# A change to a kernel

A Trainium2 kernel in raw Bass. Each change is traced through the code before it is run; then its result is given, and at the end why.

## The inputs

From the reference program:

~~~python
D_MODEL = 1024
BATCH = 1
SEQ = 512
DEPTH = 1
D_MIX = 2 * D_MODEL
D_ATT = D_MIX // 2
ATT_HEAD_DIM = 64
ATT_HEADS = D_ATT // ATT_HEAD_DIM
ATT_STEPS = 128
DILATIONS = (1, 4, 16)
D_SSM = D_MIX - D_ATT
SSM_HEAD_DIM = 64
SSM_HEADS = D_SSM // SSM_HEAD_DIM
SSM_GROUPS = 2
SSM_STATE = 128
CONV_WIDTH = 4
CHUNK = 128
D_CONV = D_SSM + 2 * SSM_GROUPS * SSM_STATE
D_IN_PROJ = 4 * D_ATT + D_SSM + D_CONV + SSM_HEADS
SPLITS = (D_ATT, 2 * D_ATT, 3 * D_ATT, 4 * D_ATT, 4 * D_ATT + D_SSM, 4 * D_ATT + D_SSM + D_CONV)
NORM_EPS = 1e-5
N_MIXERS = 2
EPS = 1e-6
GDN_QK_HEADS = 8
GDN_V_HEADS = 16
GDN_HEAD_DIM = 128
GDN_CONV = 4
GDN_CHUNK = 64
GDN_QK_W = GDN_QK_HEADS * GDN_HEAD_DIM
GDN_V_W = GDN_V_HEADS * GDN_HEAD_DIM
GDN_CONV_W = 2 * GDN_QK_W + GDN_V_W
GDN_IN = GDN_CONV_W + GDN_V_W + 2 * GDN_V_HEADS
NSA_HEADS = 16
NSA_GROUPS = 4
NSA_HPG = NSA_HEADS // NSA_GROUPS
NSA_HEAD_DIM = 64
NSA_CMP_LEN = 32
NSA_CMP_STRIDE = 16
NSA_SLC_LEN = 64
NSA_TOP_K = 8
def setup_inputs(seed=0):
    out = dict(first_inputs(seed))
    for name, value in second_inputs(seed + 1).items():
        if name != "x":
            out[name + "_2"] = value
    return out
def setup_inputs(seed=0):
    import zlib
    import numpy as np
    out = dict(_drawn_inputs(seed))
    spreads = {}
    factors = {'conv_b': 3.586, 'ada_b_2': 5.19, 'gdn_norm_w_2': 3.151}
    for name, (base, spread) in spreads.items():
        noise = np.random.default_rng([zlib.crc32(name.encode()), seed]).standard_normal(out[name].shape)
        drawn = base * np.exp(spread * noise) if base else spread * noise
        out[name] = jnp.asarray(drawn.astype(out[name].dtype))
    for name, factor in factors.items():
        out[name] = (out[name] * factor).astype(out[name].dtype)
    return out
~~~

## The kernel

This version passes the check below. Parts that the changes do not touch are left out, as marked.

~~~python
from contextlib import ExitStack
import numpy as np
import concourse.bass as bass
from concourse import mybir
F32 = mybir.dt.float32
F32R = mybir.dt.float32r
ALU = mybir.AluOpType
ACT = mybir.ActivationFunctionType
P = 128
SEQ, D_MODEL = 512, 1024
TT = SEQ // P
KT = D_MODEL // P
HALF = KT // 2
COLS = 512
ATT_HEADS, HD = 16, 64
SSM_HEADS, SSM_GROUPS = 16, 2
# ... lines 17 to 25 left out
EPS1 = 1e-5
QK_HEADS, V_HEADS = 8, 16
D_CONV2 = 4096
D_Z2 = V_HEADS * P
MOD_COLS = 1536
EPS2 = 1e-6
# ... lines 32 to 49 left out
class Phase(ExitStack):
    used = []
    def __init__(self, nc, name):
        super().__init__()
        self.nc, self.name = nc, name
# ... lines 55 to 66 left out
    def sb(self, name, shape, dt=F32):
        return self.enter_context(self.nc.sbuf_tensor(f"{self.name}_{name}", shape, dt))
    def psum(self, name, shape, dt=F32):
        return self.enter_context(self.nc.psum_tensor(f"{self.name}_{name}", shape, dt))
    def sem(self, name):
        s = self.enter_context(self.nc.semaphore(f"{self.name}_{name}"))
        Phase.used.append(s.num)
        return s
class Own:
    def __init__(self, eng, sem, base=0):
        self.eng, self.sem, self.n, self.base = eng, sem, 0, base
    def did(self, ins):
        ins.then_inc(self.sem, 1)
        self.n += 1
        return self.n
    def wait(self, n=None):
        self.eng.wait_ge(self.sem, self.base + (self.n if n is None else n))
# ... lines 84 to 87 left out
def build(nc, a):
    ctx = ExitStack()
    with ctx:
        def sb(name, shape, dt=F32, c=ctx):
            return c.enter_context(nc.sbuf_tensor(name, shape, dt))
        masks = sb("masks", [P, 4, P])
        small = sb("small", [P, 16 * 5])
        cond = sb("cond", [P, KT])
# ... lines 96 to 102 stand in the diff
            with ExitStack() as scans:
                xbc = sb("xbc", [P, CT1, SEQ], c=scans)
                dt = sb("dt", [P, TT, SSM_HEADS], c=scans)
# ... lines 106 to 115 stand in the diff
            qkvT = sb("qkvT", [P, D_CONV2 // P, SEQ], c=scan)
            beta = sb("beta", [P, TT, V_HEADS], c=scan)
            g = sb("g", [P, TT, V_HEADS], c=scan)
            hs = second.enter_context(ExitStack())
# ... lines 120 to 131 stand in the diff
    acc = spare[:, 2048:2048 + 2 * SEQ].rearrange("p (j t) -> p j t", j=2)
    soft = spare[:, 3072:3072 + 6 * TT * SSM_HEADS].rearrange("p (n t h) -> p n t h", n=6, t=TT)
    rows = spare[:, 3456:3456 + SEQ]
    return pre, acc, soft, rows
class ConvStream:
    def __init__(self, nc, sem, pre, acc, cw, banks, dst, bias):
        self.nc, self.pre, self.acc, self.cw, self.banks, self.dst, self.bias = nc, pre, acc, cw, banks, dst, bias
        self.pre_ready = sem("pre_ready")
        self.taps_done = sem("taps_done")
        self.conv_done = sem("conv_done")
        self.tap_step = sem("tap_step")
    def read_and_silu(self, act, b, par, banks_free):
        nc = self.nc
        for pair in range(2):
            tiles = [2 * pair + j for j in range(2)]
# ... lines 147 to 162 left out
    def sum_taps(self, dve, b):
        nc, step = self.nc, 0
        for pair in range(2):
            tiles = [2 * pair + j for j in range(2)]
            step_of = {}
            for k in range(CONV):
                for e in tiles:
                    tap = self.cw[:, bass.ds(b * 4 + e, 1), k:k + 1].rearrange("p o k -> p (o k)")
                    src = self.pre[:, e % 2, k:k + SEQ]
# ... lines 172 to 176 left out
                    else:
                        dve.wait_ge(self.tap_step, b * 12 + step_of[e])
                        ins = nc.vector.scalar_tensor_tensor(out=acc, in0=src, scalar=tap, in1=acc,
# ... lines 180 to 182 left out
                    else:
                        ins.then_inc(self.tap_step, 1)
# ... lines 185 to 208 stand in the diff
    def channels(self, pe, n, par, banks, x_hi, x_lo, banks_free):
        pe.wait_ge(banks_free, n + 1)
        for s in range(2):
            self.wait_unit(pe, s, n)
            for e in range(4):
                for kk in range(HALF):
                    k = HALF * s + kk
                    cols = slice(e * P, (e + 1) * P)
                    mm = three_products(self.nc, banks[:, 4 * par + e, :], self.hi[s][:, kk, cols],
                                        self.lo[s][:, kk, cols], x_hi[:, k, :], x_lo[:, k, :], k == 0, k == KT - 1)
            mm.then_inc(self.units_used, 1)
    def tokens(self, pe, n, par, banks, x_hi, x_lo, banks_free):
        pe.wait_ge(banks_free, n + 1)
        for s in range(2):
            self.wait_unit(pe, s, n)
            for t in range(TT):
                for kk in range(HALF):
                    k = HALF * s + kk
                    rows = slice(t * P, (t + 1) * P)
                    mm = three_products(self.nc, banks[:, 4 * par + t, :], x_hi[:, k, rows], x_lo[:, k, rows],
                                        self.hi[s][:, kk, :], self.lo[s][:, kk, :], k == 0, k == KT - 1)
            mm.then_inc(self.units_used, 1)
class StepSizes:
    def __init__(self, nc, sb, sem, soft, raw, bias_row, a_log_row, n_heads, dt, adt):
        self.nc, self.raw, self.bias_row, self.a_log_row, self.dt, self.adt = nc, raw, bias_row, a_log_row, dt, adt
        self.shape = [P, TT, n_heads]
        self.soft = soft
        self.a_exp = sb("a_exp", [P, n_heads])
        self.own_s = sem("soft_step")
        self.abs_ok = sem("abs_ok")
        self.exp_ok = sem("exp_ok")
    def start(self, dve):
        nc, x = self.nc, self.soft[:, 0]
        self.own = own = Own(dve, self.own_s)
# ... lines 243 to 250 left out
    def finish(self, dve):
        nc, own = self.nc, self.own
# ... lines 253 to 259 left out
        own.wait()
        own.did(nc.vector.tensor_tensor(z2, z, z, ALU.mult))
        own.wait()
        series = log1p_series()
        own.did(nc.vector.tensor_scalar(q, z2, series[-1], None, ALU.mult))
        for c in reversed(series[:-1]):
            own.wait()
            own.did(nc.vector.scalar_tensor_tensor(out=q, in0=q, scalar=c, in1=z2, op0=ALU.add, op1=ALU.mult))
        own.wait()
        own.did(nc.vector.scalar_tensor_tensor(out=q, in0=q, scalar=1.0, in1=z, op0=ALU.add, op1=ALU.mult))
        own.wait()
        own.did(nc.vector.tensor_scalar(q, q, 2.0, None, ALU.mult))
        own.wait()
        own.did(nc.vector.scalar_tensor_tensor(out=self.dt, in0=x, scalar=0.0, in1=q, op0=ALU.max, op1=ALU.add))
        own.wait()
# ... lines 275 to 281 stand in the diff
    N_X = B_QK + B_V
    N_Z = N_X + B_X
# ... lines 284 to 290 stand in the diff
        wdt_hi = sb("wdt_hi", [P, KT, SSM_HEADS], F32R)
        wdt_lo = sb("wdt_lo", [P, KT, SSM_HEADS], F32R)
        dt_raw = sb("dt_raw", [P, TT, SSM_HEADS])
        x_st = resid[:].rearrange("p t (k c) -> p (t k) c", c=SEQ)
        XP = 4
        KP = KT // XP
        cw = sb("cw", [P, CT1, CONV + 1])
        pre, acc, soft, rows = spare_buffers(resid)
        ps = ctx.psum("ps1", [P, 8, COLS], F32)
        banks_free = sem("banks_free")
        consts_in = sem("consts_in")
        cond_ok = sem("cond_ok")
        x_in = [sem(f"x_in{i}") for i in range(XP)]
# ... lines 304 to 310 left out
        conv = ConvStream(nc, sem, pre, acc, cw, ps, xbc, True)
        steps = StepSizes(nc, sb, sem, soft, dt_raw[:], small[:, 0:SSM_HEADS], small[:, SSM_HEADS:2 * SSM_HEADS], SSM_HEADS,
# ... lines 313 to 315 left out
        def _(sp):
            for i in range(XP):
                sp.dma_start(x_st[:, KP * i:KP * (i + 1), :], xT[:, KP * i:KP * (i + 1), :]).then_inc(x_in[i], 16)
                if i == 0:
                    with nc.allow_non_contiguous_dma(reason="16 columns of w_in"):
                        sp.dma_start(wdt[:], w_in[:, :, COL_DT:COL_DT + SSM_HEADS]).then_inc(wdt_in, 16)
# ... lines 322 to 328 stand in the diff
            sp.dma_start(cond[:], a["c"]).then_inc(consts_in, 16)
            with nc.sync.Fori(1, B_QK + B_V) as n:
                load(n, n * COLS)
# ... lines 332 to 336 left out
        def _(act):
            for i in range(XP):
                ks = slice(KP * i, KP * (i + 1))
                act.wait_ge(x_in[i], 16)
                nc.scalar.activation(x_hi[:, ks, :], x_st[:, ks, :], ACT.Copy).then_inc(x_hi_ok, 1)
# ... lines 342 to 417 left out
        def _(pe):
# ... lines 419 to 428 left out
            pe.wait_ge(consts_in, 64)
# ... lines 430 to 436 left out
            for par in range(2):
                w.tokens(pe, B_QK + par, par, ps, x_hi, x_lo, banks_free)
            for b in range(B_X):
                w.channels(pe, N_X + b, (N_X + b) % 2, ps, x_hi, x_lo, banks_free)
# ... lines 441 to 447 stand in the diff
        ident = masks[:, IDENT, :]
        q_pad = sb("q_pad", [P, 2, 2, SEQ])
# ... lines 450 to 472 left out
        valued = sem("valued")
        recip_ok = sem("recip_ok")
# ... lines 475 to 481 stand in the diff
        mod_step = sem("mod_step")
# ... lines 483 to 489 left out
        def _(sp):
            def stage_qk(j, slot):
                sp.dma_start(q_pad[0:64, slot, 0, :], qk[0:64, bass.ds(j, 1), :]).then_inc(qk_in[slot], 16)
                sp.dma_start(q_pad[64:128, slot, 1, :], qk[64:128, bass.ds(j, 1), :]).then_inc(qk_in[slot], 16)
                sp.dma_start(k_st[:, slot, :], qk[:, bass.ds(j + 8, 1), :]).then_inc(qk_in[slot], 16)
            def stage_v(j, slot):
                sp.dma_start(v_st[:, slot, :, :], tok[:, :, bass.ds(j * P, P)]).then_inc(v_in[slot], 16)
# ... lines 497 to 520 left out
        def _(pe):
# ... lines 522 to 540 left out
            def values(i, hh):
# ... lines 542 to 575 left out
            def load(k, part):
                pool.dma_start(ada[part], rows[:, bass.ds(k, 1), part * MOD_COLS:(part + 1) * MOD_COLS]
                               .rearrange("p k c -> p (k c)")).then_inc(ada_in[part], 16)
# ... lines 579 to 593 left out
        def _(dve):
# ... lines 595 to 617 left out
            def finish(i, hh):
# ... lines 619 to 622 left out
                half = (hh % 2) * HD
# ... lines 624 to 649 left out
        def _(act):
# ... lines 651 to 653 left out
            def exponentials(i, hh):
                act.wait_ge(negmax_ok, i * 4 + (hh + 1))
                for n, qt in enumerate(query_tiles()):
# ... lines 657 to 660 left out
                    nc.scalar.activation(probs[:, hh, at:at + keys], probs[:, hh, at:at + keys], ACT.Exp,
                                         bias=negmax[:, hh, qt:qt + 1],
                                         accum_out=sums[:, hh, qt:qt + 1]).then_inc(exped, 1)
            with nc.scalar.Fori(0, ITER) as i:
                for hh in range(4):
                    exponentials(i, hh)
                    part, k = hh % 2, i * 2 + hh // 2
                    act.wait_ge(ada_in[part], k * 16 + 16)
# ... lines 669 to 675 stand in the diff
        G, GW = SSM_GROUPS, HPG * HD
        ident, upper, below, ones = (masks[:, m, :] for m in (IDENT, UPPER, BELOW, ONES))
# ... lines 678 to 681 left out
        E = sb("E", [P, G, HPG, P])
# ... lines 683 to 693 left out
        ps_seg = ctx.psum("ps_seg", [P, HPG, P], F32)
# ... lines 695 to 700 stand in the diff
        c_in = [sem(f"c_in{g}") for g in range(G)]
# ... lines 702 to 709 left out
        m_ok = sem("m_ok")
# ... lines 711 to 717 stand in the diff
        y_step = sem("y_step")
        st_step = sem("st_step")
        block = ctx.enter_context(nc.Block())
# ... lines 721 to 723 left out
        def _(sp):
            def stage_ab(c, g):
                at = bass.ds(c * P, P)
                sp.dma_start(stage[:, g, 0:4, :], xbc[:, 4 * g:4 * g + 4, at]).then_inc(ab_in[g], 16)
                sp.dma_start(stage[:, g, 4:6, :], xbc[:, 8 + g:12:2, at]).then_inc(ab_in[g], 16)
            def stage_c(c, g):
                sp.dma_start(c_st[:, g, :], xbc[:, 10 + g, bass.ds(c * P, P)]).then_inc(c_in[g], 16)
# ... lines 731 to 736 stand in the diff
                    stage_ab(c, g)
# ... lines 738 to 740 left out
        def _(pe):
# ... lines 742 to 749 left out
            def ahead(c, g):
# ... lines 751 to 796 left out
        def _(act):
# ... lines 798 to 800 left out
            act.wait_ge(decays_ok, 1)
# ... lines 802 to 807 stand in the diff
                    act.wait_ge(xskip_ok, c * 2 + (g + 1))
                    act.wait_ge(xdt_ok, c * 2 + (g + 1))
                    nc.scalar.activation(xs_tok[:, g], ps_x[:], ACT.Copy).then_inc(xs_out, 1)
                    act.wait_ge(cb_made, c * 2 + (g + 1))
                    act.wait_ge(st_made, c * 2 + (g + 1))
                    nc.scalar.activation(b_tok[:, g, :], ps_c[:, 0, :], ACT.Copy).then_inc(b_out, 1)
# ... lines 814 to 819 stand in the diff
            dve.sem_inc(cb_ok, 1)
# ... lines 821 to 827 left out
            def ahead(c, g):
# ... lines 829 to 871 left out
        def _(pool):
# ... lines 873 to 875 left out
            def step(c, g):
                heads = slice(g * HPG, (g + 1) * HPG)
                pool.wait_ge(seg_made, c * 2 + (g + 1))
                pool.sem_inc(gate, 1)
# ... lines 880 to 885 left out
                pool.sem_inc(gate, 1)
# ... lines 887 to 889 left out
                pool.wait_ge(st_made, c * 2 + (g + 1))
# ... lines 891 to 901 stand in the diff
    ctx = Phase(nc, "output2" if second else "output1")
# ... lines 903 to 909 stand in the diff
        row_g = sb("row_g", [P, D_MODEL])
        row_b = sb("row_b", [P, D_MODEL])
# ... lines 912 to 918 stand in the diff
        ps_m = ctx.psum("ps_m", [P, 4, COLS], F32)
        ps_t = ctx.psum("ps_t", [P, 4, COLS], F32)
        consts_in = sem("consts_in")
        x_in = sem("x_in")
        sum_ok = sem("sum_ok")
        pool_step = sem("pool_step")
        factor_ok = sem("factor_ok")
        scaled = sem("scaled")
# ... lines 927 to 930 left out
        added = sem("added")
# ... lines 932 to 937 stand in the diff
        def _(sp):
# ... lines 939 to 952 stand in the diff
                sp.dma_start(resid[:], a["x"].rearrange("(t p) d -> p t d", p=P)).then_inc(x_in, 16)
# ... lines 954 to 961 stand in the diff
                    sp.dma_start(a["out"].rearrange("(t p) d -> p t d", p=P)[:, t, :], resid[:, t, :]).then_inc(out_s, 16)
# ... lines 963 to 965 left out
        def _(pe):
            pe.sem_inc(w.units_used, 2)
            done = 0
# ... lines 969 to 976 stand in the diff
                        tr = nc.tensor.transpose(ps_t[:, e % 4, t * P:(t + 1) * P], tokens[:, t, e * P:(e + 1) * P], ident)
# ... lines 978 to 988 left out
            for half in range(NH):
                for j in range(UNITS):
# ... lines 991 to 993 left out
                    if half == 0:
                        pe.wait_ge(m_lo_ok, HALF * (j + 1))
                    for t in range(TT):
                        if half and j == 0:
                            pe.wait_ge(added, (half - 1) * TT + t + 1)
                        for kk in range(HALF):
                            k = HALF * j + kk
                            rows = slice(t * P, (t + 1) * P)
# ... lines 1002 to 1005 left out
                    mm.then_inc(w.units_used, 1)
                    if half == 0 and j < 2:
                        turn(TURNS[j + 1])
# ... lines 1009 to 1030 stand in the diff
                high(e)
            for u in range(3, NH * UNITS):
                round_unit(u)
            for t in range(TT):
                act.wait_ge(added, (1 if second else NH) * TT + t + 1)
                nc.scalar.activation(junk[:], resid[:, t, :], ACT.Square, accum_out=row_f[:, t:t + 1])\
                    .then_inc(sum_ok, 1)
                act.wait_ge(sum_ok, (0 if second else TT) + t + 1)
        @block.gpsimd
# ... lines 1040 to 1069 stand in the diff
                                               in1=m_hi[:, e, :], op0=ALU.mult, op1=ALU.subtract).then_inc(m_lo_ok, 1)
            def wait_products(half, t):
                if t < TT - 1:
                    dve.wait_ge(acc_made, (TT - 1) * half + t + 1)
                else:
                    dve.wait_ge(w.units_used, UNITS * (half + 1) + 2)
            if second:
                junk_v = junk[:].rearrange("p (j c) -> p j c", c=P)
                nc.vector.tensor_tensor(junk_v, ident.unsqueeze(1).broadcast_to([P, KT, P]),
                                        gate_col.unsqueeze(2).broadcast_to([P, KT, P]), ALU.mult).then_inc(gate_row, 1)
# ... lines 1080 to 1099 stand in the diff
                        own.did(nc.vector.tensor_tensor(junk2[:, (t % 2) * COLS:(t % 2 + 1) * COLS], ps_m[:, t, :],
                                                        row_b[:, cols], ALU.mult))
                        own.wait()
                        nc.vector.tensor_tensor(x, x, junk2[:, (t % 2) * COLS:(t % 2 + 1) * COLS], ALU.add)\
                            .then_inc(added, 1)
                    else:
# ... lines 1106 to 1117 stand in the diff
                low(e)
            dve.wait_ge(x_in, 16)
# ... lines 1120 to 1155 stand in the diff
        cw = sb("cw", [P, D_CONV2 // P, CONV])
# ... lines 1157 to 1163 stand in the diff
        ba_out = sem("ba_out")
        zeroed = sem("zeroed")
        conv = ConvStream(nc, sem, pre, acc, cw, ps, qkvT, False)
        beta_step = sem("beta_step")
        steps = StepSizes(nc, sb, sem, soft, ba[:, :, V_HEADS:], small[:, 3 * V_HEADS:4 * V_HEADS],
                          small[:, 4 * V_HEADS:5 * V_HEADS], V_HEADS, ba[:, :, V_HEADS:], g[:])
# ... lines 1170 to 1181 stand in the diff
        @block.scalar
        def _(act):
            act.wait_ge(wba_in, 16)
            nc.scalar.activation(wba_hi[:], wba[:], ACT.Copy).then_inc(ba_split, 1)
            w.round(act, 0, 0)
            act.wait_ge(ba_made, 1)
            nc.scalar.activation(rows[0:N_BA, :], ps[0:N_BA, 7, :], ACT.Copy).then_inc(ba_out, 1)
# ... lines 1189 to 1243 left out
        def _(pe):
# ... lines 1245 to 1256 left out
            with nc.tensor.Fori(0, B_CONV // 2) as i:
                for par in range(2):
                    w.channels(pe, i * 2 + par, par, ps, h_hi, h_lo, banks_free)
# ... lines 1260 to 1266 stand in the diff
        NB, HB = 2, 4
        ident, upper, below, ones = (masks[:, m, :] for m in (IDENT, UPPER, BELOW, ONES))
# ... lines 1269 to 1292 left out
        half = sb("half", [P, 2, HB * TT])
# ... lines 1294 to 1298 left out
        S = sb("S", [P, 2, P])
        junk = sb("junk", [P, 2, P])
# ... lines 1301 to 1312 left out
        E, steps = (flat(raw[0][:])[:, s * 1024:(s + 1) * 1024].rearrange("p (m c) -> p m c", c=P) for s in range(2))
# ... lines 1314 to 1319 left out
        consts_in = sem("consts_in")
        own_p = sem("own_p")
        sums_ok, decays_ok = sem("sums_ok"), sem("decays_ok")
        own_s = sem("own_s")
# ... lines 1324 to 1347 left out
        v_made, v_out, z_made, u_ok2 = (sem(n) for n in ("v_made", "v_out", "z_made", "u_ok2"))
# ... lines 1349 to 1355 left out
        gate, gate_v = sem("gate"), sem("gate_v")
# ... lines 1357 to 1370 left out
        def _(sp):
# ... lines 1372 to 1379 left out
            with nc.sync.Fori(0, NB) as i:
# ... lines 1381 to 1390 left out
                for j in range(1, HB):
                    sp.wait_ge(vt_made, at(i, 1, j - 1, 1))
                    stage_v(i, j)
# ... lines 1394 to 1399 stand in the diff
                mm = nc.tensor.matmul(psA[:, 0, n * P:n * P + TT * V_HEADS], mask, flat(g[:]), start=True, stop=True)
            mm.then_inc(sums_ok, 1)
# ... lines 1402 to 1811 left out
    ctx = Phase(nc, "modulate")
    with ctx:
        sb, sem = ctx.sb, ctx.sem
# ... lines 1815 to 1903 left out
    a["x1"] = nc.dram_tensor("x1_kept", (SEQ, D_MODEL), F32, kind="Internal").ap()
# ... lines 1905 to 1908 left out
~~~

## The check

Each version is built for the chip and then run in the instruction-level simulator with its race detector on. The run must end, and the outputs must be finite and agree with the reference within bounds. A version can fail by a data race, a semaphore race, a deadlock, NaN or inf, wrong values, a read of memory that it has not written, or a refusal by the build. The simulator fills memory that was never written with NaN and refuses most reads of bytes that still belong to an earlier tile.

## Change 1, to the kernel above

~~~diff
--- before.py
+++ after.py
@@ -96,7 +96,11 @@
         resid = sb("resid", [P, TT, D_MODEL])
         modc = sb("modc", [P, 3 * KT])
         row_f = sb("row_f", [P, TT])
+        att_f = sb("att_f", [P, TT])
+        wba = sb("wba", [P, KT, 2 * V_HEADS])
+        wba_in = ctx.enter_context(nc.semaphore("wba_in"))
         raw = [sb(f"raw{i}", [P, HALF, COLS]) for i in range(2)]
+        ahead = [ctx.enter_context(nc.semaphore(f"ahead{i}")) for i in range(2)]
         pool_dmas = [ctx.enter_context(nc.semaphore(f"pool_dma{i}")) for i in range(3)]
         with ExitStack() as first:
             tok = sb("tok", [P, TT, 3 * 1024], c=first)
@@ -106,10 +110,10 @@
                 adt = sb("adt", [P, TT, SSM_HEADS], c=scans)
                 with ExitStack() as heads:
                     qk = sb("qk", [P, 16, SEQ], c=heads)
-                    projections1(nc, a, raw, masks, small, cond, resid, qk, tok, xbc, dt, adt)
-                    attention(nc, a, raw, masks, cond, modc, qk, tok, pool_dmas)
-                ssd(nc, a, masks, small, tok, xbc, dt, adt)
-            output_projection(nc, a, raw, masks, resid, row_f, tok[:, :, 1024:], a["w_out"], False, None)
+                    projections1(nc, a, ahead, raw, masks, small, cond, resid, qk, tok, xbc, dt, adt)
+                    attention(nc, a, resid, raw, masks, cond, modc, qk, tok, pool_dmas)
+                ssd(nc, a, ahead, raw, att_f, masks, small, tok, xbc, dt, adt)
+            output_projection(nc, a, ahead, wba, wba_in, raw, masks, resid, row_f, tok[:, :, 1024:], a["w_out"], False, None)
         with ExitStack() as second:
             z = sb("z", [P, TT, D_Z2], c=second)
             scan = second.enter_context(ExitStack())
@@ -120,12 +124,15 @@
             h_hi = sb("h_hi", [P, KT, SEQ], F32R, c=hs)
             h_lo = sb("h_lo", [P, KT, SEQ], F32R, c=hs)
             modulate(nc, a, masks, resid, row_f, modc, h_hi, h_lo)
-            projections2(nc, a, raw, masks, resid, small, h_hi, h_lo, qkvT, z, beta, g)
+            projections2(nc, a, ahead, wba, wba_in, raw, masks, resid, small, h_hi, h_lo, qkvT, z, beta, g)
             hs.close()
             Phase.clear_semaphores(nc)
-            gated_deltanet(nc, a, masks, resid, raw, qkvT, z, beta, g)
+            gated_deltanet(nc, a, ahead, masks, resid, raw, qkvT, z, beta, g)
             scan.close()
-            output_projection(nc, a, raw, masks, resid, row_f, z, a["gdn_w_out"], True, modc[:, 2 * KT:])
+            output_projection(nc, a, ahead, wba, wba_in, raw, masks, resid, row_f, z, a["gdn_w_out"], True, modc[:, 2 * KT:])
+def resid_units(resid):
+    both = resid[:].rearrange("p t (k c) -> p (t k) c", c=COLS)
+    return [both[:, 0:HALF, :], both[:, HALF:KT, :]]
 def spare_buffers(resid):
     spare = resid[:].rearrange("p t d -> p (t d)")
     pre = spare[:, 0:2 * (CONV - 1 + SEQ)].rearrange("p (j t) -> p j t", j=2)
@@ -185,24 +192,34 @@
                         step += 1
                         step_of[e] = step
 class WeightStream:
-    def __init__(self, nc, sem, sb, raw):
-        self.nc, self.raw = nc, raw
+    def __init__(self, nc, sem, sb, raw, ahead, projection, first=None):
+        self.nc, self.raw, self.ahead, self.ahead_count = nc, raw, ahead, 16 * projection
+        self.first = first or raw
         self.hi = [sb(f"w_hi{i}", [P, HALF, COLS], F32R) for i in range(2)]
         self.lo = [sb(f"w_lo{i}", [P, HALF, COLS], F32R) for i in range(2)]
         self.landed = [sem(f"landed{i}") for i in range(2)]
         self.hi_ready = sem("hi_ready")
         self.lo_ready = sem("lo_ready")
         self.units_used = sem("units_used")
+    @staticmethod
+    def load_ahead(sp, ahead, to, w, order=(0, 1)):
+        for s in order:
+            sp.dma_start(to[s], w[:, HALF * s:HALF * (s + 1), 0:COLS]).then_inc(ahead[s], 16)
     def load(self, sp, s, n, src):
         sp.wait_ge(self.lo_ready, n * 2 + (s + 1))
         sp.dma_start(self.raw[s][:], src).then_inc(self.landed[s], 16)
     def round(self, act, s, n):
-        act.wait_ge(self.landed[s], n * 16 + 16)
+        if isinstance(n, int) and n == 0:
+            act.wait_ge(self.ahead[s], self.ahead_count)
+        else:
+            act.wait_ge(self.landed[s], n * 16)
         act.wait_ge(self.units_used, n * 2 + (s + 1))
-        self.nc.scalar.activation(self.hi[s][:], self.raw[s][:], ACT.Copy).then_inc(self.hi_ready, 1)
+        self.nc.scalar.activation(self.hi[s][:], self.source(s, n)[:], ACT.Copy).then_inc(self.hi_ready, 1)
+    def source(self, s, n):
+        return self.first[s] if isinstance(n, int) and n == 0 else self.raw[s]
     def rest(self, dve, s, n):
         dve.wait_ge(self.hi_ready, n * 2 + (s + 1))
-        self.nc.vector.tensor_tensor(self.lo[s][:], self.raw[s][:], self.hi[s][:], ALU.subtract)\
+        self.nc.vector.tensor_tensor(self.lo[s][:], self.source(s, n)[:], self.hi[s][:], ALU.subtract)\
             .then_inc(self.lo_ready, 1)
     def wait_unit(self, pe, s, n):
         pe.wait_ge(self.lo_ready, n * 2 + (s + 3))
@@ -275,7 +292,7 @@
         own.did(nc.vector.scalar_tensor_tensor(out=self.adt, in0=self.dt, scalar=-1.0,
                                                in1=self.a_exp[:].unsqueeze(1).broadcast_to(self.shape),
                                                op0=ALU.mult, op1=ALU.mult))
-def projections1(nc, a, raw, masks, small, cond, resid, qk, tok, xbc, dt, adt):
+def projections1(nc, a, ahead, raw, masks, small, cond, resid, qk, tok, xbc, dt, adt):
     w_in = a["w_in"][0].rearrange("(k p) c -> p k c", p=P)
     xT = a["xT"].rearrange("(k p) t -> p k t", p=P)
     B_QK, B_V, B_X, B_Z = 4, 2, D_CONV1 // COLS, 4
@@ -284,7 +301,7 @@
     ctx = Phase(nc, "projections1")
     with ctx:
         sb, sem = ctx.sb, ctx.sem
-        w = WeightStream(nc, sem, sb, raw)
+        w = WeightStream(nc, sem, sb, raw, ahead, 1)
         x_hi = sb("x_hi", [P, KT, SEQ], F32R)
         x_lo = sb("x_lo", [P, KT, SEQ], F32R)
         wdt = sb("wdt", [P, KT, SSM_HEADS])
@@ -322,7 +339,7 @@
             def load(n, col):
                 for s in range(2):
                     w.load(sp, s, n, w_in[:, HALF * s:HALF * (s + 1), bass.ds(col, COLS)])
-            load(0, 0)
+            w.load_ahead(sp, ahead, [r[:] for r in raw], w_in)
             sp.dma_start(masks[:], a["masks"]).then_inc(consts_in, 16)
             sp.dma_start(small[:], a["small"].partition_broadcast(P)).then_inc(consts_in, 16)
             sp.dma_start(cw[:], a["conv1"]).then_inc(consts_in, 16)
@@ -441,7 +458,7 @@
             with nc.tensor.Fori(0, B_Z // 2) as i:
                 for j in range(2):
                     w.tokens(pe, i * 2 + (N_Z + j), (N_Z + j) % 2, ps, x_hi, x_lo, banks_free)
-def attention(nc, a, raw, masks, cond, modc, qk, tok, pool_dmas):
+def attention(nc, a, resid, raw, masks, cond, modc, qk, tok, pool_dmas):
     ctx = Phase(nc, "attention")
     with ctx:
         sb, sem = ctx.sb, ctx.sem
@@ -475,7 +492,7 @@
         y_norm = sem("y_norm")
         y_done = sem("y_done")
         gate = sem("gate")
-        mod_acc = sb("mod_acc", [P, 3 * D_MODEL])
+        mod_acc = resid[:].rearrange("p t d -> p (t d)")[:, 0:3 * D_MODEL]
         ada = [raw[i][:].rearrange("p k c -> p (k c)")[:, 0:MOD_COLS] for i in range(2)]
         mod_b = sb("mod_b", [P, 3 * KT])
         ada_in, mod_b_in = pool_dmas[0:2], pool_dmas[2]
@@ -669,7 +686,7 @@
                     act.sem_inc(mod_gate, 1)
                     nc.scalar.activation(ada[part], ada[part], ACT.Copy,
                                          scale=cond[:, bass.ds(k, 1)]).then_inc(mod_scaled, 1)
-def ssd(nc, a, masks, small, tok, xbc, dt, adt):
+def ssd(nc, a, ahead, raw, att_f, masks, small, tok, xbc, dt, adt):
     ctx = Phase(nc, "ssd")
     with ctx:
         sb, sem = ctx.sb, ctx.sem
@@ -695,6 +712,10 @@
         ps_yd = ctx.psum("ps_yd", [P, HPG, P], F32)
         ps_yo = ctx.psum("ps_yo", [P, HPG, HD], F32)
         ps_st = ctx.psum("ps_st", [P, HPG, HD], F32)
+        junk = sb("junk", [P, D_MODEL])
+        half_neg = sb("half_neg", [P, TT])
+        att_sq = sem("att_sq")
+        att_step = sem("att_step")
         sums_ok = sem("sums_ok")
         decays_ok = sem("decays_ok")
         ab_in = [sem(f"ab_in{g}") for g in range(G)]
@@ -711,7 +732,7 @@
         xdt_ok = sem("xdt_ok")
         xdte_ok = sem("xdte_ok")
         xskip_ok = sem("xskip_ok")
-        gate = sem("gate")
+        gate, gate_a = sem("gate"), sem("gate_a")
         yd_made = sem("yd_made")
         yo_made = sem("yo_made")
         st_made = sem("st_made")
@@ -731,6 +752,7 @@
             for g in range(G):
                 stage_ab(0, g)
                 stage_c(0, g)
+            WeightStream.load_ahead(sp, ahead, [r[:] for r in raw], a["w_out"][0].rearrange("(k p) c -> p k c", p=P))
             with nc.sync.Fori(1, TT) as c:
                 for g in range(G):
                     sp.wait_ge(cb_made, c * 2 + (g - 1))
@@ -802,6 +824,7 @@
             act.sem_inc(xs_out, 1)
             act.sem_inc(b_out, 1)
             act.sem_inc(e_ok, 1)
+            act.sem_inc(att_sq, 1)
             with nc.scalar.Fori(0, TT) as c:
                 for g in range(G):
                     act.wait_ge(xs_turned, c * 2 + (g + 1))
@@ -814,6 +837,14 @@
                     act.wait_ge(seg_made, c * 2 + (g + 3))
                     act.wait_ge(m_ok, c * 2 + (g + 1))
                     nc.scalar.activation(E[:, g], ps_seg[:], ACT.Exp).then_inc(e_ok, 1)
+                act.wait_ge(att_sq, c + 1)
+                act.sem_inc(gate_a, 1)
+                nc.scalar.activation(junk[:], tok[:, bass.ds(c, 1), D_MODEL:2 * D_MODEL].rearrange("p c d -> p (c d)"),
+                                     ACT.Square, accum_out=att_f[:, bass.ds(c, 1)]).then_inc(att_sq, 1)
+            act.wait_ge(att_step, 3)
+            for t in range(TT):
+                rows = tok[:, t, D_MODEL:2 * D_MODEL]
+                nc.scalar.activation(rows, rows, ACT.Copy, scale=att_f[:, t:t + 1])
         @block.vector
         def _(dve):
             nc.vector.memset(state[:], 0.0).then_inc(st_step, 1)
@@ -891,11 +922,18 @@
                 pool.sem_inc(gate, 1)
                 e_row = decays[:, 1, bass.ds(c, 1), heads].rearrange("p c h -> p (c h)")
                 nc.gpsimd.tensor_tensor(xdte[:, g], xdt[:, g], head_row(e_row), ALU.mult).then_inc(xdte_ok, 1)
+            nc.gpsimd.memset(half_neg[:], -0.5).then_inc(att_step, 1)
             with nc.gpsimd.Fori(0, TT) as c:
                 for g in range(G):
                     step(c, g)
-def output_projection(nc, a, raw, masks, resid, row_f, tokens, w_out, second, gate_col):
+            pool.wait_ge(att_sq, TT + 1)
+            pool.wait_ge(att_step, 1)
+            nc.gpsimd.tensor_scalar(att_f[:], att_f[:], 1.0 / D_MODEL, EPS1, ALU.mult, ALU.add).then_inc(att_step, 1)
+            pool.wait_ge(att_step, 2)
+            nc.gpsimd.tensor_tensor(att_f[:], att_f[:], half_neg[:], ALU.pow).then_inc(att_step, 1)
+def output_projection(nc, a, ahead, wba, wba_in, raw, masks, resid, row_f, tokens, w_out, second, gate_col):
     w_v = w_out[0].rearrange("(k p) c -> p k c", p=P)
+    w_next = a["gdn_w_in"][0].rearrange("(k p) c -> p k c", p=P)
     MT = 16
     UNITS = MT // HALF
     NH = D_MODEL // COLS
@@ -903,7 +941,8 @@
     with ctx:
         sb, sem = ctx.sb, ctx.sem
         ident = masks[:, IDENT, :]
-        w = WeightStream(nc, sem, sb, raw)
+        first = resid_units(resid) if second else raw
+        w = WeightStream(nc, sem, sb, raw, ahead, 4 if second else 2, first)
         m_hi = sb("m_hi", [P, MT, SEQ], F32R)
         m_lo = sb("m_lo", [P, MT, SEQ], F32R)
         m_g = sb("m_g", [P, MT])
@@ -912,7 +951,7 @@
         junk = sb("junk", [P, D_MODEL])
         stats = sb("stats", [P, TT, 2, 6])
         mean_var = sb("mean_var", [P, TT, 2])
-        sumsq = sb("sumsq", [P, 2 * TT])
+        sumsq = sb("sumsq", [P, TT])
         ln_f = sb("ln_f", [P, TT])
         junk2 = sb("junk2", [P, D_MODEL])
         half_neg = sb("half_neg", [P, 2 * TT])
@@ -932,6 +971,7 @@
         own_s = sem("own_s")
         gate_row = sem("gate_row")
         last_ok = sem("last_ok")
+        var_ok = sem("var_ok")
         out_s = sem("out_s")
         block = ctx.enter_context(nc.Block())
         @block.sync
@@ -939,14 +979,12 @@
             def load_unit(u):
                 half, j = divmod(u, UNITS)
                 src = w_v[:, HALF * j:HALF * (j + 1), half * COLS:(half + 1) * COLS]
-                if u < 2:
-                    sp.dma_start(raw[u][:], src).then_inc(w.landed[u], 16)
-                else:
-                    w.load(sp, u % 2, u // 2 - 1, src)
-            for u in range(2):
-                load_unit(u)
+                if not second or u >= 4:
+                    sp.wait_ge(w.lo_ready, u - 1)
+                sp.dma_start(raw[u % 2][:], src).then_inc(w.landed[u % 2], 16)
             if second:
-                sp.dma_start(resid[:], a["x1"].rearrange("(t p) d -> p t d", p=P)).then_inc(x_in, 16)
+                load_unit(2)
+                load_unit(3)
                 sp.dma_start(m_g[:], a["gdn_g"]).then_inc(consts_in, 16)
                 sp.dma_start(row_g[:], a["final_g"].partition_broadcast(P)).then_inc(consts_in, 16)
             else:
@@ -954,8 +992,17 @@
                 sp.dma_start(m_g[:], a["mix_g"]).then_inc(consts_in, 16)
                 sp.dma_start(row_g[:], a["ln_g"].partition_broadcast(P)).then_inc(consts_in, 16)
                 sp.dma_start(row_b[:], a["ln_b"].partition_broadcast(P)).then_inc(consts_in, 16)
-            for u in range(2, NH * UNITS):
+            if second:
+                sp.wait_ge(w.lo_ready, 2)
+                sp.dma_start(resid[:], a["x1"].rearrange("(t p) d -> p t d", p=P)).then_inc(x_in, 16)
+            for u in range(4 if second else 2, NH * UNITS):
                 load_unit(u)
+            if not second:
+                with nc.allow_non_contiguous_dma(reason="32 columns"):
+                    sp.dma_start(wba[:], w_next[:, :, D_CONV2 + D_Z2:]).then_inc(wba_in, 16)
+                for s in range(2):
+                    sp.wait_ge(w.lo_ready, NH * UNITS - 1 + s)
+                    w.load_ahead(sp, ahead, [r[:] for r in raw], w_next, (s,))
             if second:
                 for t in range(TT):
                     sp.wait_ge(last_ok, t + 1)
@@ -969,8 +1016,8 @@
             def turn(n):
                 nonlocal done
                 for e in range(done, done + n):
-                    if not second:
-                        pe.wait_ge(scaled, 4 if e < MT // 2 else 8)
+                    if not second and e >= MT // 2:
+                        pe.wait_ge(scaled, TT)
                     if e >= 4:
                         pe.wait_ge(m_lo_ok, e - 3)
                     for t in range(TT):
@@ -1009,22 +1056,22 @@
         @block.scalar
         def _(act):
             def round_unit(u):
-                act.wait_ge(w.landed[u % 2], 16 * (u // 2 + 1))
-                act.wait_ge(w.units_used, u + 1)
-                nc.scalar.activation(w.hi[u % 2][:], raw[u % 2][:], ACT.Copy).then_inc(w.hi_ready, 1)
+                w.round(act, u % 2, u // 2)
             def high(e):
                 act.wait_ge(turned, e + 1)
                 nc.scalar.activation(m_hi[:, e, :], ps_t[:, e % 4, :], ACT.Identity, scale=m_g[:, e:e + 1]).then_inc(m_hi_ok, 1)
+            round_unit(0)
+            act.wait_ge(consts_in, 32 if second else 48)
+            for e in range(4):
+                high(e)
             if not second:
                 for t in range(TT):
                     if t:
                         act.wait_ge(sum_ok, t)
-                    nc.scalar.activation(junk[:], tokens[:, t, 0:D_MODEL], ACT.Square,
+                    nc.scalar.activation(junk[:], tokens[:, t, D_MODEL:], ACT.Square,
                                          accum_out=sumsq[:, t:t + 1]).then_inc(sum_ok, 1)
-            round_unit(0)
             round_unit(1)
-            act.wait_ge(consts_in, 32 if second else 48)
-            for e in range(12):
+            for e in range(4, 12):
                 high(e)
             round_unit(2)
             for e in range(12, MT):
@@ -1040,30 +1087,32 @@
         def _(pool):
             nc.gpsimd.memset(half_neg[:], -0.5).then_inc(pool_step, 1)
             steps = 1
-            def rsqrt(values, scale, eps):
+            def rsqrt(values, of, scale, eps):
                 nonlocal steps
                 pool.wait_ge(pool_step, steps)
-                nc.gpsimd.tensor_scalar(values, values, scale, eps, ALU.mult, ALU.add).then_inc(pool_step, 1)
+                nc.gpsimd.tensor_scalar(values, of, scale, eps, ALU.mult, ALU.add).then_inc(pool_step, 1)
                 steps += 1
                 pool.wait_ge(pool_step, steps)
                 nc.gpsimd.tensor_tensor(values, values, half_neg[:, 0:values.shape[-1]], ALU.pow).then_inc(factor_ok, 1)
             if not second:
                 pool.wait_ge(sum_ok, TT)
-                pool.wait_ge(own_s, TT)
-                rsqrt(sumsq[:], 1.0 / D_MODEL, EPS1)
-                pool.wait_ge(last_ok, 1)
-                nc.gpsimd.tensor_copy(ln_f[:], mean_var[:, :, 1]).then_inc(pool_step, 1)
-                steps += 1
-                rsqrt(ln_f[:], 1.0, EPS1)
-            pool.wait_ge(sum_ok, TT if second else 2 * TT)
-            rsqrt(row_f[:], 1.0 / D_MODEL, EPS2)
+                rsqrt(sumsq[:], sumsq[:], 1.0 / D_MODEL, EPS1)
+            def layer_factor(t):
+                pool.wait_ge(var_ok, t + 1)
+                rsqrt(ln_f[:, t:t + 1], mean_var[:, t, 1:2], 1.0, EPS1)
+            def last_factor(t):
+                pool.wait_ge(sum_ok, (0 if second else TT) + t + 1)
+                rsqrt(row_f[:, t:t + 1], row_f[:, t:t + 1], 1.0 / D_MODEL, EPS2)
+            for n in range(TT + 2):
+                if not second and n < TT:
+                    layer_factor(n)
+                if n >= 2:
+                    last_factor(n - 2)
         @block.vector
         def _(dve):
             own = Own(dve, own_s)
             def rest(u):
-                dve.wait_ge(w.hi_ready, u + 1)
-                nc.vector.tensor_tensor(w.lo[u % 2][:], raw[u % 2][:], w.hi[u % 2][:], ALU.subtract)\
-                    .then_inc(w.lo_ready, 1)
+                w.rest(dve, u % 2, u // 2)
             def low(e):
                 dve.wait_ge(m_hi_ok, e + 1)
                 nc.vector.scalar_tensor_tensor(out=m_lo[:, e, :], in0=ps_t[:, e % 4, :], scalar=m_g[:, e:e + 1],
@@ -1080,20 +1129,9 @@
                 dve.wait_ge(gate_row, 2)
                 nc.vector.tensor_copy(row_b[:], ps_m[:, 0:2, :].rearrange("p a b -> p (a b)")).then_inc(gate_row, 1)
                 dve.wait_ge(gate_row, 3)
-            else:
-                for t in range(TT):
-                    own.did(nc.vector.tensor_tensor_reduce(junk2[:], tokens[:, t, D_MODEL:], tokens[:, t, D_MODEL:],
-                                                           1.0, 0.0, ALU.mult, ALU.add, sumsq[:, TT + t:TT + t + 1]))
-                    own.wait()
-                dve.wait_ge(factor_ok, 1)
-                for half in range(2):
-                    for t in range(TT):
-                        rows = tokens[:, t, half * D_MODEL:(half + 1) * D_MODEL]
-                        nc.vector.tensor_scalar(rows, rows, sumsq[:, half * TT + t:half * TT + t + 1], None,
-                                                ALU.mult).then_inc(scaled, 1)
-            def residual(half):
+            def residual(half, tiles):
                 cols = slice(half * COLS, (half + 1) * COLS)
-                for t in range(TT):
+                for t in tiles:
                     wait_products(half, t)
                     x = resid[:, t, cols]
                     if second:
@@ -1106,12 +1144,21 @@
                         nc.vector.scalar_tensor_tensor(out=x, in0=x, scalar=ALPHA, in1=ps_m[:, t, :],
                                                        op0=ALU.mult, op1=ALU.add).then_inc(added, 1)
                 if not second:
-                    for t in range(TT):
+                    for t in tiles:
                         dve.wait_ge(added, half * TT + t + 1)
                         own.did(nc.vector.bn_stats(stats[:, t, half, :], resid[:, t, cols]))
             rest(0)
+            for e in range(4):
+                low(e)
             rest(1)
-            for e in range(12):
+            for e in range(4, 8):
+                low(e)
+            if not second:
+                dve.wait_ge(factor_ok, 1)
+                for t in range(TT):
+                    rows = tokens[:, t, D_MODEL:]
+                    nc.vector.tensor_scalar(rows, rows, sumsq[:, t:t + 1], None, ALU.mult).then_inc(scaled, 1)
+            for e in range(8, 12):
                 low(e)
             rest(2)
             for e in range(12, MT):
@@ -1120,36 +1167,41 @@
             for u in range(3, NH * UNITS):
                 rest(u)
                 if u == UNITS:
-                    residual(0)
-            residual(1)
-            if second:
-                dve.wait_ge(factor_ok, 1)
-                for t in range(TT):
-                    nc.vector.scalar_tensor_tensor(out=resid[:, t, :], in0=resid[:, t, :], scalar=row_f[:, t:t + 1],
-                                                   in1=row_g[:], op0=ALU.mult, op1=ALU.mult).then_inc(last_ok, 1)
-            else:
-                own.wait()
-                for t in range(TT):
-                    own.did(nc.vector.bn_aggr(mean_var[:, t, :], stats[:, t, :, :].rearrange("p a b -> p (a b)")))
-                own.wait()
-                dve.sem_inc(last_ok, 1)
-                for t in range(TT):
+                    residual(0, range(TT))
+            def before_factor(t):
+                residual(1, (t,))
+                if not second:
+                    own.wait()
+                    nc.vector.bn_aggr(mean_var[:, t, :], stats[:, t, :, :].rearrange("p a b -> p (a b)"))\
+                        .then_inc(var_ok, 1)
+                    dve.wait_ge(var_ok, t + 1)
                     own.did(nc.vector.scalar_tensor_tensor(out=resid[:, t, :], in0=resid[:, t, :],
                                                            scalar=mean_var[:, t, 0:1], in1=row_g[:],
                                                            op0=ALU.subtract, op1=ALU.mult))
-                dve.wait_ge(factor_ok, 2)
-                for t in range(TT):
-                    own.wait(own.n - TT + 1 + t)
+                    return own.n
+            def after_factor(t, step):
+                if second:
+                    dve.wait_ge(factor_ok, t + 1)
+                    nc.vector.scalar_tensor_tensor(out=resid[:, t, :], in0=resid[:, t, :], scalar=row_f[:, t:t + 1],
+                                                   in1=row_g[:], op0=ALU.mult, op1=ALU.mult).then_inc(last_ok, 1)
+                else:
+                    dve.wait_ge(factor_ok, 2 + t + max(0, t - 2))
+                    own.wait(step)
                     nc.vector.scalar_tensor_tensor(out=resid[:, t, :], in0=resid[:, t, :], scalar=ln_f[:, t:t + 1],
                                                    in1=row_b[:], op0=ALU.mult, op1=ALU.add).then_inc(added, 1)
-def projections2(nc, a, raw, masks, resid, small, h_hi, h_lo, qkvT, z, beta, g):
+            step_of = {}
+            for t in range(TT + 1):
+                if t < TT:
+                    step_of[t] = before_factor(t)
+                if t:
+                    after_factor(t - 1, step_of[t - 1])
+def projections2(nc, a, ahead, wba, wba_in, raw, masks, resid, small, h_hi, h_lo, qkvT, z, beta, g):
     w_in = a["gdn_w_in"][0].rearrange("(k p) c -> p k c", p=P)
     B_CONV, B_Z, N_BA = D_CONV2 // COLS, D_Z2 // COLS, 2 * V_HEADS
     ctx = Phase(nc, "project2")
     with ctx:
         sb, sem = ctx.sb, ctx.sem
-        w = WeightStream(nc, sem, sb, raw)
-        wba = sb("wba", [P, KT, N_BA])
+        w = WeightStream(nc, sem, sb, raw, ahead, 3)
         wba_hi = sb("wba_hi", [P, KT, N_BA], F32R)
         wba_lo = sb("wba_lo", [P, KT, N_BA], F32R)
         ba = sb("ba", [P, TT, N_BA])
@@ -1157,7 +1209,6 @@
         pre, acc, soft, rows = spare_buffers(resid)
         ps = ctx.psum("ps", [P, 8, COLS])
         banks_free = sem("banks_free")
-        wba_in = sem("wba_in")
         cw_in = sem("cw_in")
         ba_split = sem("ba_split")
         ba_made = sem("ba_made")
@@ -1170,12 +1221,9 @@
         block = ctx.enter_context(nc.Block())
         @block.sync
         def _(sp):
-            with nc.allow_non_contiguous_dma(reason="32 columns of w_in"):
-                sp.dma_start(wba[:], w_in[:, :, D_CONV2 + D_Z2:]).then_inc(wba_in, 16)
             def load(n):
                 for s in range(2):
                     w.load(sp, s, n, w_in[:, HALF * s:HALF * (s + 1), bass.ds(n * COLS, COLS)])
-            load(0)
             sp.dma_start(cw[:], a["conv2"]).then_inc(cw_in, 16)
             with nc.sync.Fori(1, B_CONV + B_Z) as n:
                 load(n)
@@ -1260,7 +1308,7 @@
             with nc.tensor.Fori(0, B_Z // 2) as i:
                 for par in range(2):
                     w.tokens(pe, i * 2 + (B_CONV + par), par, ps, h_hi, h_lo, banks_free)
-def gated_deltanet(nc, a, masks, resid, raw, qkvT, z, beta, g):
+def gated_deltanet(nc, a, ahead, masks, resid, raw, qkvT, z, beta, g):
     ctx = Phase(nc, "gdn")
     with ctx:
         sb, sem = ctx.sb, ctx.sem
@@ -1394,6 +1442,8 @@
                     if j >= 2:
                         sp.wait_ge(qs_made, at(i, 3, j - 2, 3))
                         stage(i, j)
+            sp.wait_ge(v_made, NB * HB * 6)
+            WeightStream.load_ahead(sp, ahead, resid_units(resid), a["gdn_w_out"][0].rearrange("(k p) c -> p k c", p=P))
         @block.tensor
         def _(pe):
             for n, mask in enumerate((upper, below, ones)):
~~~

### Trace

1. Hunks in order.
- Top level: new `att_f`, `wba`, `wba_in`, `ahead[0..1]`, and the call sites.
- `resid_units`: two views of `resid`.
- `WeightStream`: the units of `n` = 0 wait on `ahead`, later units on `landed` with `n * 16`, and a `first` source.
- `projections1`: loads through `load_ahead`.
- `attention`: `mod_acc` becomes a view of `resid`.
- `ssd`: prefetch of `w_out` into `raw`, squares into `att_f`, a pool rsqrt, in-place scaling of `tok[:, t, 1024:2048]`; semaphores `att_sq`, `att_step`, `gate_a`.
- `output_projection`: prefetch, reordered rounding, per-tile layer norm, new `var_ok`, and changed counts on `factor_ok`.
- `projections2`: first loads removed.
- `gated_deltanet`: prefetch of `gdn_w_out` into `resid`.

2. Do the `ahead` counts fit? Four phases each add 16 per slot: `projections1`, `ssd`, the tail of output 1, the tail of `gated_deltanet`. The waits are `16 * projection` with projections 1, 2, 3, 4, so 16, 32, 48, 64. The semaphores are opened directly on `nc.semaphore`, so they are not in `Phase.used`. Each count belongs to one DMA, whose successor on the slot is issued in a later phase. The counts fit.

3. Does `landed` agree? In `projections1` the first `load` has n = 1, giving 16, and `round` for n = 1 waits `n * 16` = 16. In output 1, unit 2 raises `landed[0]` to 16 and `round_unit(2)` calls `w.round(act, 0, 1)`, which waits 16. Unit 6 raises it to 48 and n = 3 waits 48. In output 2, units 2 and 3 are loaded without a wait, since units 0 and 1 lie in `resid`; unit 4 waits `lo_ready` 3, meaning units 0 to 2 are split. These close.

4. Is `raw` free for the output 1 tail? Slot 0 was last used by unit 6, and the wait is `NH * UNITS - 1 + s` = 7, which is unit 6's `rest`. Slot 1 waits 8, unit 7's. `rest` itself waits `hi_ready`, so ScalarE has finished reading too. `modulate` is not given `raw`. Closed.

5. Is `resid` free in output 2? `x1` is loaded after `sp.wait_ge(w.lo_ready, 2)`, which follows `rest(0)` and `rest(1)`, the last readers of the two views; DVE waits `x_in` before `residual`. The views have 8 rows of 512, split 0:4 and 4:8, equal to a unit's shape. In `gated_deltanet` the wait `v_made >= 48` guards the overwrite; the users of `resid` there are left out, so that is not decided.

6. `ssd` squares: `att_sq` starts at 1; trip c waits c + 1 and adds 1, so c = 0 waits 1, c = 2 waits 3, c = 3 waits 4, and the end value is 5. The pool waits `TT + 1` = 5. `att_step` runs 1 (memset), 2, 3, with a wait before each dependent step, and ScalarE waits 3 before it scales rows. `junk` is rewritten only after the prior square completes. The first half of `tokens` is `tok[:, :, 1024:2048]`, so the factor goes to the same columns as before. `sp` uses the outer `ahead`, since `def ahead(c, g)` is local to the other engines' functions.

7. Front of output 1: could the new order block? ScalarE does unit 0, `high(0..3)`, four squares, unit 1, then `high(4..11)`. TensorE waits `scaled >= 4` only for e >= 8. DVE scales after `low(7)`, needing `factor_ok` 1, which needs `sum_ok` 4 from the squares. Transposes 0 to 7 need no scaling, so the chain advances. `TURNS` is not shown.

8. Layer norm factors. Pool order: sums (1), layer 0 (2), layer 1 (3), layer 2 (4), last 0 (5), layer 3 (6). DVE waits `2 + t + max(0, t - 2)`: 2, 3, 4, 6. Exact. Last 0 needs ScalarE's square of tile 0, which needs `added >= 9`.

9. Does `added` still count what its waits suppose? It is raised by `residual` and, in output 1, also by `after_factor`. DVE issue order is now: `residual(0, range(TT))` gives 1 to 4; `before_factor(0)` gives 5; `before_factor(1)` gives 6; `after_factor(0)` gives 7; `before_factor(2)` gives 8; `after_factor(1)` gives 9; `before_factor(3)` gives 10; then 11 and 12.
ScalarE's waits 9, 10, 11, 12 for tiles 0 to 3 need increments 7, 9, 11, 12, so they are late enough, and last 0 comes after increment 9, which depends on layer 1 only: no cycle.

10. The other reader is DVE itself, `dve.wait_ge(added, half * TT + t + 1)`, before `bn_stats(stats[:, t, half, :], resid[:, t, cols])`. For half 1: t = 0 waits 5 and its write is increment 5. t = 1 waits 6, write 6. t = 2 waits 7, but its write is increment 8; 7 comes from `after_factor(0)`, which writes `resid[:, 0, :]`. t = 3 waits 8, but its write is increment 10.
So at t = 2 the `scalar_tensor_tensor` into `resid[:, 2, 512:1024]` is followed directly by `bn_stats` of those bytes, with a wait that can pass before the write has completed.

11. Is there another order between the two? `own.wait()` comes after `bn_stats`, not before. `wait_products` precedes the write. `after_factor(0)`'s own waits concern earlier instructions. Only queue order on VectorE remains. The Trainium skill's VectorE page states that the DRAIN does not make a same-engine read after write safe without a semaphore, with stale tails measured. The old code raised `added` for the layer norm only after all eight residual increments, so its counts were exact; the interleaving broke that.

12. Output 2: its `after_factor` raises `last_ok`, and `bn_stats` is skipped, so `added` is exact there.

13. Weighing: the unordered pair in output 1 occurs on every run, at tiles 2 and 3, and a race detector should report it as a read after write on `resid`. Space growth is small in the phases that can be summed. The hidden use of `resid` in `gated_deltanet` comes later. The forecast is a data race.

Verdict before the run: it fails with a data race (chance of passing: 5 in 100).

### Result

The version failed with a data race.

~~~text
RaceCondition: Single-core race (core 0)
READ(resid) without proper synchronization with prior op WRITE(resid) which is DVE instruction #460, but this READ is only synchronized with DVE instructions through #459.
Prior Instruction I-3979 : DVE TensorScalarPtr wait:S[output1_acc_made]>=6 out=[dt.float32@resid_set+2560:[[4096, 128], [1, 512]]] in=[dt.float32@resid_set+2560:[[4096, 128], [1, 512]], 1.189207115002721, dt.float32@output1_ps_m_set+1024:[[2048, 128], [1, 512]]] op0=AluOpType.mult reverse0=False op1=AluOpType.add reverse1=False apply_transpose=False is_tensor_scalar_addr=False is_scalar_tensor_tensor=True is_tensor_tensor_scan=False negate_second_output=False  update:S[output1_added]++1
Current Instruction I-3981 : DVE BNStats wait:S[output1_added]>=7 out=[dt.float32@output1_stats_set+30:[[48, 128], [1, 6]]] in=[dt.float32@resid_set+2560:[[4096, 128], [1, 512]]]  update:S[output1_own_s]++1
~~~

## Trying a fix

Step 10 found it. I-3981 is tile 2's `bn_stats`, waiting `output1_added` >= 7; I-3979, DVE #460, is the residual write to `resid` that raises it to 8. This repair supplies counts 5, 6, 8, 10 in half 1, which also mends tile 3.

~~~diff
--- before.py
+++ after.py
@@ -1146,5 +1146,5 @@
                 if not second:
                     for t in tiles:
-                        dve.wait_ge(added, half * TT + t + 1)
+                        dve.wait_ge(added, half * (TT + max(0, t - 1)) + t + 1)
                         own.did(nc.vector.bn_stats(stats[:, t, half, :], resid[:, t, cols]))
             rest(0)
~~~

Half 0 keeps 1 to 4; half 1 waits 5, 6, 8 and 10, each the residual write just issued, so no wait needs a later instruction and none deadlocks. ScalarE's counts 9 to 12 and the `factor_ok` counts are untouched and still fit. The main risk is a later fault that this one hid, likely the prefetch into `resid` at the end of `gated_deltanet`, whose readers are left out. A pass is somewhat more likely than not. Chance of passing: 66 in 100.

The patched version passed the check.

The run confirms that the waits 5, 6, 8 and 10 satisfy the race detector at tiles 2 and 3; the patched version was not run on a chip. The patch cures the fault: each `bn_stats` of half 1 now waits for the write of its own tile. It gives up no part of the change. The `gated_deltanet` prefetch, which the forecast guessed at from left-out readers, showed no fault in the run.

## Why change 1 failed

The rule is that a wait for at least a count on a shared semaphore covers a write that raises it only if the count cannot be reached without that write's own increment. Before the change all eight residual increments came before any layer-norm one, so `half * TT + t + 1` named each tile's own write. The change puts increments of `after_factor` between them, and the waits of tiles 2 and 3 in half 1 were left as they were.

A chip is exposed: the VectorE page of the Trainium skill says the DRAIN does not make a same-engine read-after-write safe. This kernel on a chip: not run.

The trace in hindsight. Steps 9 to 11 decided it: increments numbered in DVE issue order, the waits set against them, and the VectorE rule that leaves queue order insufficient. A statement in step 10 is false: it calls DVE the other reader of `added`, but TensorE reads it too, in `pe.wait_ge(added, (half - 1) * TT + t + 1)`. For half 1 those waits are 1 to 4, which `residual(0, range(TT))` alone raises, so they stay exact and the verdict is unaffected. The first run confirms tile 2; it stopped before tile 3, and the patched version corrects the waits of both. Its pass also agrees with the closings of steps 2 to 8 in the simulator. Step 5 left the users of `resid` in `gated_deltanet` open because their lines are left out, and step 7 left `TURNS` open.

To carry over. When a change interleaves stages that raise one semaphore, number its increments in the new order and check that no absolute wait can pass without the increment of the write it must cover, same-engine VectorE waits included. A wait may count further than that write, as ScalarE's 9 for increment 7 does, if the further increments do not depend on it.
